# A change to a kernel

A Trainium2 kernel in raw Bass for eight cores. Each change is traced through the code before it is run; then its result is given, and at the end why.

## The reference

~~~python
import jax, jax.numpy as jnp
from jax import lax
import numpy as np
D_MODEL = 1024
BATCH = 8
SEQ = 2048
DEPTH = 1
D_MIX = D_MODEL
RET_WIDTH = D_MIX // 2
POOL_WIDTH = D_MIX - RET_WIDTH
RET_HEADS = 4
RET_HEAD_DIM = RET_WIDTH // RET_HEADS
RET_CHUNK = 128
ROPE_BASE = 10000.0
POOL_WINDOWS = (2, 4, 8, 16)
POOL_GROUPS = len(POOL_WINDOWS)
POOL_GROUP_DIM = POOL_WIDTH // POOL_GROUPS
IN_COLS = 4 * RET_WIDTH + POOL_WIDTH
N_GROUPS = 4
EXPERTS_PER_GROUP = 8
N_EXPERTS = N_GROUPS * EXPERTS_PER_GROUP
TOP_K_INNER = 2
D_EXPERT = 256
ALPHA = (2.0 * DEPTH) ** 0.25
BETA = (8.0 * DEPTH) ** -0.25
LN_EPS = 1e-5
kernel_name = "hymba_retention_pool_hiermoe_deepnorm_adaln"
def _layer_norm(x, w=None, b=None):
    xf = x.astype(jnp.float32)
    mu = jnp.mean(xf, axis=-1, keepdims=True)
    var = jnp.mean(jnp.square(xf - mu), axis=-1, keepdims=True)
    y = (xf - mu) * lax.rsqrt(var + LN_EPS)
    if w is not None:
        y = y * w.astype(jnp.float32) + b.astype(jnp.float32)
    return y.astype(x.dtype)
def _rotary(t, cos, sin):
    t1, t2 = jnp.split(t, 2, axis=-1)
    return jnp.concatenate([t1 * cos - t2 * sin, t1 * sin + t2 * cos], axis=-1)
def _retention(q, k, v):
    B, S, H, Dh = q.shape
    nc = S // RET_CHUNK
    lg = jnp.log1p(-jnp.exp2(-5.0 - jnp.arange(H, dtype=jnp.float32)))
    qc = q.reshape(B, nc, RET_CHUNK, H, Dh)
    kc = k.reshape(B, nc, RET_CHUNK, H, Dh)
    vc = v.reshape(B, nc, RET_CHUNK, H, Dh)
    i = jnp.arange(RET_CHUNK, dtype=jnp.float32)
    rel = i[:, None] - i[None, :]
    dmat = jnp.where(rel[None] >= 0, jnp.exp(jnp.maximum(rel, 0.0)[None] * lg[:, None, None]), 0.0)
    scores = jnp.einsum('bnchd,bnmhd->bnhcm', qc, kc) * dmat[None, None]
    intra = jnp.einsum('bnhcm,bnmhd->bnchd', scores, vc)
    k_decay = jnp.exp((RET_CHUNK - 1.0 - i)[None, :] * lg[:, None])
    kv = jnp.einsum('bnmhd,hm,bnmhe->nbhde', kc, k_decay, vc)
    chunk_decay = jnp.exp(RET_CHUNK * lg)[None, :, None, None]
    def step(state, kv_n):
        return state * chunk_decay + kv_n, state
    _, prev = lax.scan(step, jnp.zeros((B, H, Dh, Dh), jnp.float32), kv)
    q_decay = jnp.exp((i + 1.0)[:, None] * lg[None, :])
    cross = jnp.einsum('bnchd,nbhde,ch->bnche', qc, prev, q_decay)
    return (intra + cross).reshape(B, S, H, Dh)
def _multi_scale_pool(p):
    B, S, _ = p.shape
    pf = p.astype(jnp.float32)
    cs = jnp.concatenate([jnp.zeros((B, 1, POOL_WIDTH), jnp.float32), jnp.cumsum(pf, axis=1)], axis=1)
    t = jnp.arange(S)
    outs = []
    for g, w in enumerate(POOL_WINDOWS):
        lo_c, hi_c = g * POOL_GROUP_DIM, (g + 1) * POOL_GROUP_DIM
        csg = cs[:, :, lo_c:hi_c]
        upper = csg[:, 1:]
        lower = jnp.pad(csg[:, :S - w + 1], ((0, 0), (w - 1, 0), (0, 0)))
        count = jnp.minimum(t + 1, w).astype(jnp.float32)[None, :, None]
        outs.append((upper - lower) / count - pf[:, :, lo_c:hi_c])
    return jnp.stack(outs, axis=2)
def _hier_moe(u, w_group, b_group, w_router, b_router, w1, w3, w2):
    T = u.shape[0]
    gp = jax.nn.softmax((u @ w_group + b_group).astype(jnp.float32), axis=-1)
    g_prob, g_idx = lax.top_k(gp, 1)
    el = (u @ w_router + b_router).astype(jnp.float32).reshape(T, N_GROUPS, EXPERTS_PER_GROUP)
    sel = jnp.take_along_axis(el, g_idx[:, :, None], axis=1)[:, 0]
    top_v, top_i = lax.top_k(sel, TOP_K_INNER)
    cw = g_prob * jax.nn.softmax(top_v, axis=-1)
    within = jnp.einsum('tk,tke->te', cw, jax.nn.one_hot(top_i, EXPERTS_PER_GROUP, dtype=jnp.float32))
    gates = (jax.nn.one_hot(g_idx[:, 0], N_GROUPS, dtype=jnp.float32)[:, :, None] * within[:, None, :]).astype(u.dtype)
    y = jnp.zeros_like(u)
    for grp in range(N_GROUPS):
        h = jax.nn.silu(jnp.einsum('td,edf->tef', u, w1[grp])) * jnp.einsum('td,edf->tef', u, w3[grp])
        h = h * gates[:, grp, :, None]
        y = y + jnp.einsum('tef,efd->td', h, w2[grp])
    return y
def setup_inputs(seed: int = 0) -> dict:
    key = jax.random.key(seed)
    ks = jax.random.split(key, 24)
    D = D_MODEL
    nrm = jax.random.normal
    col_gain = jnp.concatenate([
        jnp.ones((2 * RET_WIDTH,), jnp.float32),
        jnp.full((RET_WIDTH,), BETA, jnp.float32),
        jnp.ones((RET_WIDTH,), jnp.float32),
        jnp.full((POOL_WIDTH,), BETA, jnp.float32),
    ])
    return {
        "x": nrm(ks[0], (BATCH, SEQ, D), jnp.float32),
        "c": nrm(ks[1], (BATCH, D), jnp.float32),
        "positions": jnp.broadcast_to(jnp.arange(SEQ, dtype=jnp.int32), (BATCH, SEQ)),
        "w_ada": nrm(ks[2], (DEPTH, D, 6 * D), jnp.float32) * D ** -0.5,
        "b_ada": 0.02 * nrm(ks[3], (DEPTH, 6 * D), jnp.float32),
        "w_in": nrm(ks[4], (DEPTH, D, IN_COLS), jnp.float32) * D ** -0.5 * col_gain,
        "ret_gn_w": 1.0 + 0.02 * nrm(ks[5], (DEPTH, RET_WIDTH), jnp.float32),
        "w_pool": nrm(ks[6], (DEPTH, POOL_GROUPS, POOL_GROUP_DIM, POOL_GROUP_DIM), jnp.float32) * POOL_GROUP_DIM ** -0.5,
        "pool_scale": 1.0 + 0.02 * nrm(ks[7], (DEPTH, POOL_WIDTH), jnp.float32),
        "w_out": nrm(ks[8], (DEPTH, D_MIX, D), jnp.float32) * D_MIX ** -0.5 * BETA,
        "ln1_w": 1.0 + 0.02 * nrm(ks[9], (DEPTH, D), jnp.float32),
        "ln1_b": 0.02 * nrm(ks[10], (DEPTH, D), jnp.float32),
        "w_group": nrm(ks[11], (DEPTH, D, N_GROUPS), jnp.float32) * D ** -0.5,
        "b_group": 0.01 * nrm(ks[12], (DEPTH, N_GROUPS), jnp.float32),
        "w_router": nrm(ks[13], (DEPTH, D, N_EXPERTS), jnp.float32) * D ** -0.5,
        "b_router": 0.01 * nrm(ks[14], (DEPTH, N_EXPERTS), jnp.float32),
        "w1": nrm(ks[15], (DEPTH, N_GROUPS, EXPERTS_PER_GROUP, D, D_EXPERT), jnp.float32) * D ** -0.5 * BETA,
        "w3": nrm(ks[16], (DEPTH, N_GROUPS, EXPERTS_PER_GROUP, D, D_EXPERT), jnp.float32) * D ** -0.5 * BETA,
        "w2": nrm(ks[17], (DEPTH, N_GROUPS, EXPERTS_PER_GROUP, D_EXPERT, D), jnp.float32) * D_EXPERT ** -0.5 * BETA,
        "ln2_w": 1.0 + 0.02 * nrm(ks[18], (DEPTH, D), jnp.float32),
        "ln2_b": 0.02 * nrm(ks[19], (DEPTH, D), jnp.float32),
    }
def reference(x, c, positions, w_ada, b_ada, w_in, ret_gn_w, w_pool, pool_scale, w_out,
              ln1_w, ln1_b, w_group, b_group, w_router, b_router, w1, w3, w2, ln2_w, ln2_b):
    B, S, D = x.shape
    inv_freq = ROPE_BASE ** (-jnp.arange(0, RET_HEAD_DIM, 2, dtype=jnp.float32) / RET_HEAD_DIM)
    ang = positions.astype(jnp.float32)[..., None] * inv_freq
    cos, sin = jnp.cos(ang)[:, :, None, :], jnp.sin(ang)[:, :, None, :]
    c_act = jax.nn.silu(c)
    for l in range(DEPTH):
        ada = (c_act @ w_ada[l] + b_ada[l])[:, None, :]
        shift1, scale1, gate1, shift2, scale2, gate2 = jnp.split(ada, 6, axis=-1)
        u = _layer_norm(x) * (1.0 + scale1) + shift1
        proj = u @ w_in[l]
        q, k, v, g, p = jnp.split(proj, [RET_WIDTH, 2 * RET_WIDTH, 3 * RET_WIDTH, 4 * RET_WIDTH], axis=-1)
        hs = (B, S, RET_HEADS, RET_HEAD_DIM)
        qr = _rotary(q.reshape(hs).astype(jnp.float32), cos, sin)
        kr = _rotary(k.reshape(hs).astype(jnp.float32), cos, sin) * RET_HEAD_DIM ** -0.5
        r = _retention(qr, kr, v.reshape(hs).astype(jnp.float32))
        r_mu = jnp.mean(r, axis=-1, keepdims=True)
        r_var = jnp.mean(jnp.square(r - r_mu), axis=-1, keepdims=True)
        r = ((r - r_mu) * lax.rsqrt(r_var + LN_EPS)).reshape(B, S, RET_WIDTH) * ret_gn_w[l]
        ret_out = jax.nn.silu(g) * r.astype(x.dtype)
        pooled = _multi_scale_pool(p).astype(x.dtype)
        pool_out = jnp.einsum('bsgc,gcd->bsgd', pooled, w_pool[l]).reshape(B, S, POOL_WIDTH) * pool_scale[l]
        mix = jnp.concatenate([ret_out, pool_out], axis=-1) @ w_out[l]
        x = _layer_norm(ALPHA * x + gate1 * mix, ln1_w[l], ln1_b[l])
        u2 = _layer_norm(x) * (1.0 + scale2) + shift2
        y = _hier_moe(u2.reshape(B * S, D), w_group[l], b_group[l], w_router[l], b_router[l],
                      w1[l], w3[l], w2[l]).reshape(B, S, D)
        x = _layer_norm(ALPHA * x + gate2 * y, ln2_w[l], ln2_b[l])
    return x
~~~

## The kernel

This version passes the check below. Parts that the changes do not touch are left out, as marked.

~~~python
import numpy as np
from contextlib import ExitStack
import concourse.bass as bass
import concourse.mybir as mybir
from concourse.bass_utils import run_bass_kernel_spmd
F32 = mybir.dt.float32
BF16 = mybir.dt.bfloat16
I32 = mybir.dt.int32
ALU = mybir.AluOpType
AF = mybir.ActivationFunctionType
AX = mybir.AxisListType
T = 2048
D = 1024
NT = 16
H = 4
NE = 32
ALPHA = 2.0 ** 0.25
LN_EPS = 1e-5
POOL_WINDOWS = (2, 4, 8, 16)
BIG = 1.0e9
TWO_PI = float(2.0 * np.pi)
CAP = 256
NOV = 15
NU = NE + NOV
# ... lines 25 to 30 stand in the diff
GRAN = 16
DMA_SEMS = {"sp": 24, "pool": 24}
class Prog:
# ... lines 34 to 39 stand in the diff
        self.regs = {}
    def region(self, name, off, n):
        self.reg[name] = (off, n)
    def _keys(self, name):
        r = self.reg.get(name)
        if r is None:
            return (name,)
        return range(r[0] // GRAN, (r[0] + r[1] + GRAN - 1) // GRAN)
    def _add(self, eng, fns, reads, writes, cost, mb, rank):
        if eng in ("act", "dve"):
            pr = [r for r in reads if r.startswith("pb")]
            reads = [r for r in reads if not r.startswith("pb")]
            writes = list(writes) + pr
        i = len(self.ops)
        preds = set()
        for name in reads:
            for k in self._keys(name):
# ... lines 57 to 59 left out
                s[1].append(i)
        for name in writes:
            for k in self._keys(name):
                s = self.state.setdefault(k, [None, []])
                if s[0] is not None:
                    preds.add(s[0])
                preds.update(s[1])
                self.state[k] = [i, []]
        preds.discard(i)
        self.ops.append([eng, fns, preds, cost, mb, rank])
        return i
# ... lines 71 to 79 stand in the diff
            self.bulk.append(i)
        return i
    def schedule(self):
        n = len(self.ops)
        succ = [[] for _ in range(n)]
        left = [0] * n
        for i, o in enumerate(self.ops):
            left[i] = len(o[2])
            for p in o[2]:
                succ[p].append(i)
        lat = {"pe": 0.45, "act": 0.2, "dve": 0.15, "pool": 0.25, "sp": 0.2}
# ... lines 91 to 93 left out
        for i in range(n):
            if not left[i]:
                ready[self.ops[i][0]].append(i)
# ... lines 97 to 100 left out
        while len(order) < n:
            best = None
            for e in ENGS:
# ... lines 104 to 106 left out
                c = min((self.ops[i][5] + i, i) for i in ready[e] if est[i] <= t0 + 0.02)
# ... lines 108 to 111 left out
            order.append(i)
            eng, _, _, cost, mb, _ = self.ops[i]
            self.starts[i] = (t0, cost)
            t0 = max(t0, est[i])
            if mb is None:
                free[e] = t0 + cost
# ... lines 118 to 136 left out
    def emit(self, nc, stack):
# ... lines 138 to 145 left out
        for i in order:
            eng, fns, preds, _, mb, _ = self.ops[i]
            sn = seen[eng]
            waits = {}
            need = [info[p] for p in preds]
            key = None
            if mb is not None:
                key = ("d", eng, nd[eng] % DMA_SEMS[eng])
# ... lines 154 to 168 left out
            if mb is None:
                cnt[eng] += 1
                info[i] = (eng, cnt[eng], dict(sn), len(info))
                streams[eng].append((list(waits.items()), fns, eng))
            else:
                dval[key] = dval.get(key, 0) + 16
                info[i] = (key, dval[key], dict(sn), len(info))
                streams[eng].append((list(waits.items()), fns, key))
        sems = {}
        for e in ENGS:
            sems[e] = stack.enter_context(nc.semaphore("s_" + e))
        for key in dval:
            sems[key] = stack.enter_context(nc.semaphore("d_%s_%d" % (key[1], key[2])))
# ... lines 182 to 204 left out
def _consts():
# ... lines 206 to 215 left out
    invf = (np.concatenate([inv_freq, inv_freq]) / (2 * np.pi))[:, None]
# ... lines 217 to 220 left out
    amat = np.zeros((128, 3, 4, 128), np.float64)
# ... lines 222 to 231 left out
    rcst = np.zeros((128, 288), np.float64)
    rcst[:, 0:128] = np.arange(128)[None, :]
    for k in range(2):
        for n in range(NT):
            rcst[:, 128 + k * NT + n] = k * T + n * 128 + m + 1.0
    rcst[:, 160:192] = 4096 * np.arange(32)[None, :]
    rcst[:, 192:256] = (32 * (np.arange(64) // 2) + np.arange(64) % 2)[None, :]
    rcst[:, 256:271] = np.arange(15)[None, :]
    rcst[:, 271] = m
    rcst[:, 272:279] = (CAP * np.arange(1, 8))[None, :]
    rcst[:, 279:281] = np.arange(2)[None, :]
# ... lines 243 to 246 left out
    small[:, 8:9] = invf
    f = lambda a: np.ascontiguousarray(a.astype(np.float32))
    return dict(rcst=f(rcst), tri=f(tri), ident=f(np.eye(128)), perm=f(perm), mask=f(mask.reshape(128, 512)),
                small=f(small), amat=f(amat.reshape(128, 1536))), cd
# ... lines 251 to 254 left out
def build_nc():
    consts, CD = _consts()
    nc = bass.Bass("TRN2", target_bir_lowering=False)
    def din(name, shape, dt=F32):
        return nc.dram_tensor(name, list(shape), dt, kind="ExternalInput").ap()
    x = din("x", [T, D])
    cols = din("cols", [128, 64])
    pos = din("pos", [1, T], I32)
    w_ada = din("w_ada", [128, 12 * 4096])
    w_in = din("w_in", [128, 5 * 4096])
    w_pool = din("w_pool", [128, 512])
    w_out = din("w_out", [128, 8192])
    ln1w = din("ln1w", [1, D]); ln1b = din("ln1b", [1, D])
    ln2w = din("ln2w", [1, D]); ln2b = din("ln2b", [1, D])
    wr = din("wr", [128, 288]); br = din("br", [1, 36])
    w123 = din("w123", [NE * 128, 6144])
    c_rt = din("rcst", [128, 288]); c_tri = din("tri", [128, 128])
    c_ident = din("ident", [128, 128]); c_perm = din("perm", [128, 128])
# ... lines 273 to 278 stand in the diff
    X, CAT, WO, S0 = 0, 16384, 24576, 28672
    st = ExitStack()
    with st:
        M = st.enter_context(nc.sbuf_tensor("M", [128, 50632], F32))
        RC = st.enter_context(nc.sbuf_tensor("RC", [128, 1552], F32))
        G2 = st.enter_context(nc.sbuf_tensor("G2", [128, 1024], F32))
        pps = [st.enter_context(nc.psum_tensor("pp%d" % i, [128, 1024], F32)) for i in range(4)]
# ... lines 286 to 291 left out
        def B(names, off, ncol, dt=F32, pat=None, **kw):
            for nm in (names if isinstance(names, (list, tuple)) else [names]):
                P.region(nm, off, ncol)
            v = M[:, off:off + ncol]
            if dt != F32:
                v = v.bitcast(dt)
            if pat:
                v = v.rearrange(pat, **kw)
            return v
# ... lines 301 to 305 left out
        def dve(fn, reads, writes, cost, **kw):
            return P.op("dve", fn, reads, writes, cost, **kw)
        def act(fn, reads, writes, cost, **kw):
            return P.op("act", fn, reads, writes, cost, **kw)
        def pe(fns, reads, writes, cost, **kw):
            return P.op("pe", fns, reads, writes, cost, **kw)
        ident = C(128); identb = C(64, BF16); permb = C(64, BF16)
        colsb = C(64)
        ccol, bcol, psc, gnc = colsb[:, 0:8], colsb[:, 8:56], colsb[:, 56:60], colsb[:, 60:64]
        adaCol = C(48); cbf = C(4, BF16); sm = C(16)
        vdec, epsq, invf = sm[:, 0:4], sm[:, 4:8], sm[:, 8:9]
        wr_sb = C(288).rearrange("p (k n) -> p k n", k=8)
        br_b = C(36); stat = C(256); gst_all = C(160); adaT = C(128); rcst = C(288); negh = C(4)
        wsl = {}
        for j, blk in enumerate(WORDER):
            wsl[blk] = B("win%d" % blk, X + j * 2048, 2048, BF16, "p (k n) -> p k n", k=8)
        uTb = [B(["uT%d_%d" % (i, k) for k in range(0)], X + 10240 + i * 2048, 2048, BF16, "p (k t) -> p k t", k=8) for i in range(2)]
        for i in range(2):
            for k in range(8):
                P.region("uT%d_%d" % (i, k), X + 10240 + i * 2048 + k * 256, 256)
        xn = [B("xn%d" % i, X + 14336 + i * 512, 512, BF16) for i in range(4)]
        ada = [B("ada%d" % i, (CAT + i * 2048) if i < 4 else (WO + (i - 4) * 2048), 2048, BF16, "p (k n) -> p k n", k=8) for i in range(6)]
        cat = []
        for t in range(NT):
            cat.append(B([], CAT + t * 512, 512, BF16, "p (k t) -> p k t", k=8))
            P.region("catlo%d" % t, CAT + t * 512, 256)
            P.region("cathi%d" % t, CAT + t * 512 + 256, 256)
        catall = M[:, CAT:CAT + 8192].bitcast(BF16).rearrange("p (n k t) -> p n k t", n=16, k=8)
        wout = B("wout", WO, 4096, BF16, "p (k d) -> p k d", k=8)
        for k in range(8):
            P.region("wout%d" % k, WO + k * 512, 512)
        s_ = S0
        cs_all = B([], s_, 2048); sn_all = B([], s_ + 2048, 2048)
        for b in range(4):
# ... lines 340 to 345 stand in the diff
        pooled = B([], s_ + 8448, 1024, BF16, "p (n g t) -> p n g t", n=4, g=4)
        for i in range(4):
            P.region("pooled%d" % i, s_ + 8448 + i * 256, 256)
        rt1 = [B("rt1%d" % i, s_ + 9472 + i * 512, 512) for i in range(2)]
        rt2 = [B("rt2%d" % i, s_ + 10496 + i * 512, 512) for i in range(2)]
        qb = [B("qb%d" % i, s_ + 11520 + i * 256, 256, BF16) for i in range(2)]
        qT = [B([], s_ + 12032 + i * 2048, 1024, BF16, "p (h t) -> p h t", h=4) for i in range(2)]
        krT = [B([], s_ + 13056 + i * 2048, 1024, BF16, "p (h t) -> p h t", h=4) for i in range(2)]
        for i in range(2):
            for h in range(4):
                P.region("q%d_%d" % (i, h), s_ + 12032 + i * 2048 + h * 256, 256)
                P.region("k%d_%d" % (i, h), s_ + 13056 + i * 2048 + h * 256, 256)
        NV = 6
        vt = [B("v%d" % i, s_ + 16128 + i * 256, 256, BF16) for i in range(NV)]
        kt = [B("kt%d" % i, s_ + 17664 + i * 256, 256, BF16) for i in range(2)]
        S = B("S", s_ + 18176, 512)
        prev = [B("prev%d" % i, s_ + 18688 + i * 256, 256, BF16) for i in range(2)]
        maskT = B("maskT", s_ + 19200, 512, F32, "p (h c) -> p h c", h=4)
        sT = [B("sT%d" % i, s_ + 19712 + i * 256, 256, BF16, "p (h c) -> p h c", h=4) for i in range(2)]
        sg = [B("sg%d" % i, s_ + 20224 + i * 256, 256, BF16) for i in range(2)]
# ... lines 366 to 408 stand in the diff
        act(lambda e: e.activation(out=cs_all, in_=cs_all, func=AF.Sin, scale=TWO_PI), ["cs%d" % b for b in range(4)], ["cs%d" % b for b in range(4)], 1.9)
        def ada_chunk(j):
            sl = j if j < 4 else 4 + j % 2
            bank = 6 + j % 2
            c0 = j * 4
            fns = []
            for i in range(4):
                for k in range(8):
                    fns.append(lambda e, i=i, k=k: e.matmul(pb(bank)[:, i:i + 1], lhsT=ada[sl][:, k, i * 128:(i + 1) * 128], rhs=cbf[:, k:k + 1],
                                                           start=(k == 0), stop=(k == 7)))
            pe(fns, ["cbf", "ada%d" % sl], ["pb%d" % bank], 3.6)
# ... lines 420 to 422 left out
            if addv:
                dve(lambda e: e.tensor_scalar(out=adaCol[:, c0:c0 + 4], in0=adaCol[:, c0:c0 + 4], scalar1=32.0, scalar2=None, op0=ALU.mult),
                    ["adaCol%d" % j], ["adaCol%d" % j], 0.12)
        def gate_row(j0, dst, key, mul):
# ... lines 427 to 435 left out
            act(lambda e: e.activation(out=dst, in_=pp(3), func=AF.Copy, scale=mul), ["pb6", "pb7"], [key], c_act(1024))
        def ln_tail(col0, key, eps, two=False):
            s1, s2, nm, rs = [stat[:, col0 + i:col0 + i + 1] for i in range(4)]
            dve(lambda e: e.tensor_scalar(out=nm, in0=s1, scalar1=-1.0 / 1024.0, scalar2=None, op0=ALU.mult), [key + "s1"], [key + "nm"], 0.13)
            dve(lambda e: e.scalar_tensor_tensor(out=rs, in0=s1, scalar=nm, in1=s2, op0=ALU.mult, op1=ALU.add), [key + "s1", key + "nm", key + "s2"], [key + "rs"], 0.15)
            dve(lambda e: e.tensor_scalar(out=rs, in0=rs, scalar1=1024.0 * eps, scalar2=None, op0=ALU.add), [key + "rs"], [key + "rs"], 0.13)
            P.op("pool", lambda e: e.tensor_tensor(out=rs, in0=rs, in1=negh[:, 0:1], op=ALU.pow), [key + "rs", "negh"], [key + "rs"], 0.65)
# ... lines 443 to 451 stand in the diff
            act(lambda e: e.activation(out=xn[i], in_=xb, func=AF.Copy, accum_out=stat[:, c0:c0 + 1]), [kx], ["xn%d" % i, key + "s1"], 1.25)
            nm, rs = ln_tail(c0, key, LN_EPS)
            dve(lambda e: e.tensor_scalar(out=xn[i], in0=xb, scalar1=nm, scalar2=rs, op0=ALU.add, op1=ALU.mult), [kx, key + "nm", key + "rs"], ["xn%d" % i], 0.81)
        def a1_block(b):
            u = uTb[b % 2]
            for j in range(4):
                bank = j % 2
# ... lines 459 to 471 left out
        def tok_proj(t, blk):
# ... lines 473 to 476 left out
            pe([lambda e, kc=kc: e.matmul(pb(bank), lhsT=u[:, kc, is_], rhs=wsl[blk][:, kc, :], start=(kc == 0), stop=(kc == 7)) for kc in range(8)],
               ["uT%d_%d" % (b % 2, kc) for kc in range(8)] + ["win%d" % blk], ["pb%d" % bank], 1.8)
            return bank
        def p_tile(t):
# ... lines 481 to 485 left out
            for g in range(4):
                gs = slice(g * 128, (g + 1) * 128)
                rhs = amat0[:, g, :] if t == 0 else amat[:, 0, g, :]
                fns.append(lambda e, gs=gs, rhs=rhs: e.matmul(pb(4)[:, gs], lhsT=pc[:, gs], rhs=rhs, start=True, stop=(t == 0)))
# ... lines 490 to 505 left out
        def rot(b, which, h):
# ... lines 507 to 511 left out
            bs = slice(b * 512, (b + 1) * 512)
# ... lines 513 to 518 left out
            dst = (qT if which == 0 else krT)[b % 2]
# ... lines 520 to 525 left out
        def ret_a(t):
# ... lines 527 to 540 left out
            if t < NT - 1:
# ... lines 542 to 544 left out
                dve(lambda e: e.tensor_tensor(out=kt[t % 2].rearrange("p (h d) -> p h d", h=4), in0=pbb(b0)[:, 0:512].rearrange("p (h d) -> p h d", h=4),
                                              in1=vdec.unsqueeze(2).to_broadcast([128, 4, 128]), op=ALU.mult),
                    ["pb%d" % b0, "sm"], ["kt%d" % (t % 2)], 0.69)
# ... lines 548 to 550 left out
                for h in range(4):
                    dve(lambda e, h=h: e.scalar_tensor_tensor(out=S[:, hsl[h]], in0=S[:, hsl[h]], scalar=CD[h], in1=pb(b2)[:, hsl[h]], op0=ALU.mult, op1=ALU.add),
# ... lines 553 to 556 left out
            for h in range(4):
                fns.append(lambda e, h=h: e.matmul(pb(7)[:, hsl[h]], lhsT=sT[t % 2][:, h, :], rhs=v[:, hsl[h]], start=True, stop=False))
                fns.append(lambda e, h=h: e.matmul(pb(7)[:, hsl[h]], lhsT=qr[:, h, is_], rhs=prev[t % 2][:, hsl[h]], start=False, stop=True))
# ... lines 560 to 568 left out
            dve(lambda e: e.tensor_tensor(out=gr, in0=gm.rearrange("p (h two) -> p h two", two=2)[:, :, 1], in1=epsq, op=ALU.add), gms + ["sm"], [gk + "r"], 0.15)
            P.op("pool", lambda e: e.tensor_tensor(out=gr, in0=gr, in1=negh, op=ALU.pow), [gk + "r", "negh"], [gk + "r"], 1.0)
            for h in range(4):
                dve(lambda e, h=h: e.tensor_scalar(out=rn[:, hsl[h]], in0=pb(7)[:, hsl[h]], scalar1=gm[:, 2 * h:2 * h + 1], scalar2=gr[:, h:h + 1],
                                                   op0=ALU.subtract, op1=ALU.mult), ["pb7", gk + "r"] + gms, ["rn"], 0.29)
            dve(lambda e: e.tensor_tensor(out=ro[t % 2], in0=rn, in1=sg[t % 2], op=ALU.mult), ["rn", "sg%d" % (t % 2)], ["ro%d" % (t % 2)], 0.69)
        def ret_b(t):
            hsl = [slice(h * 128, (h + 1) * 128) for h in range(4)]
            b3 = r_bank()
            pe([lambda e, h=h: e.transpose(out=pbb(b3)[:, hsl[h]], in_=ro[t % 2][:, hsl[h]], identity=identb) for h in range(4)],
# ... lines 579 to 605 stand in the diff
                    a1_tile(t + 4)
                if t % 2 == 1 and t < 16:
                    j = 4 + t // 2
                    ada_chunk(j)
                    if j + 2 < 12:
                        ada_load(j + 2)
                if b > 0:
                    v_tile(t - 4)
                    ret_a(t - 4)
                    if t - 5 >= 0:
                        ret_b(t - 5)
            pool_block(b)
# ... lines 618 to 624 stand in the diff
        sc2_b = B("sc2b", S0 + 8192, 1024); sh2_b = B("sh2b", S0 + 9216, 1024)
        junk = B("junk", S0 + 10240, 512, BF16)
        lgt_all = B([], S0 + 10752, 576, F32, "p (n c) -> p n c", n=16)
        for t in range(NT):
            P.region("lgt%d" % t, S0 + 10752 + t * 36, 36)
        P.region("lgt", S0 + 10752, 576)
        def a5_head():
            P.dma("pool", lambda e: e.dma_start(out=wout.rearrange("p k d -> p (k d)"), in_=w_out), writes=["wout"], mb=4.2)
            gate_row(4, gate_b, "gate_b", 1.0)
            for k in range(8):
                if k < 4:
                    dve(lambda e, k=k: e.scalar_tensor_tensor(out=wout[:, k, :], in0=wout[:, k, :], scalar=gnc[:, k:k + 1], in1=gate_b, op0=ALU.mult, op1=ALU.mult),
# ... lines 637 to 657 stand in the diff
                pe([lambda e, kc=kc, hh=hh: e.matmul(pb(2 * mp + hh), lhsT=cat[t][:, kc, :], rhs=wout[:, kc, hh * 512:(hh + 1) * 512],
                                                     start=(kc == 0), stop=(kc == 7)) for kc in range(8)],
                   ["catlo%d" % t, "cathi%d" % t, "wout"], [mk[hh]], 1.8)
# ... lines 661 to 667 stand in the diff
            dve(lambda e: e.scalar_tensor_tensor(out=at, in0=at, scalar=rs, in1=ln1b_b, op0=ALU.mult, op1=ALU.add, accum_out=stat[:, c2:c2 + 1]),
                ["ln1b", k1 + "rs"], [ka, k2 + "s1"], 1.32)
            act(lambda e: e.activation(out=junk, in_=at, func=AF.Square, accum_out=stat[:, c2 + 1:c2 + 2]), [ka], ["junk", k2 + "s2"], 1.25)
            nm2, rs2 = ln_tail(c2, k2, LN_EPS)
            xq = xn2[i]
            kx = "xn2%d" % i
            dve(lambda e: e.scalar_tensor_tensor(out=xq, in0=at, scalar=nm2, in1=sc2_b, op0=ALU.add, op1=ALU.mult), [ka, "sc2b", k2 + "nm"], [kx], 1.24)
            dve(lambda e: e.scalar_tensor_tensor(out=xq, in0=xq, scalar=rs2, in1=sh2_b, op0=ALU.mult, op1=ALU.add), ["sh2b", k2 + "rs"], [kx], 1.24)
            P.dma("pool", lambda e: e.dma_start(out=u2d[t * 128:(t + 1) * 128, :], in_=xq), reads=[kx], writes=["u2d%d" % t], mb=0.5)
            for hf in range(2):
                pe([lambda e, kc=kc: e.transpose(out=pb(2 + kc // 4)[:, (kc % 4) * 128:(kc % 4 + 1) * 128], in_=xq[:, kc * 128:(kc + 1) * 128], identity=ident)
                    for kc in range(hf * 4, hf * 4 + 4)], [kx, "ident"], ["pb%d" % (2 + hf)], 0.8)
            act(lambda e: e.activation(out=u2f[i].rearrange("p k t -> p (k t)"), in_=pp(1), func=AF.Copy), ["pb2", "pb3"], ["u2f%d" % i], c_act(1024))
            pe([lambda e, kc=kc: e.matmul(pb(4)[:, 0:36], lhsT=u2f[i][:, kc, :], rhs=wr_sb[:, kc, :], start=(kc == 0), stop=(kc == 7)) for kc in range(8)],
               ["u2f%d" % i, "wr"], ["pb4"], 2.6)
            dve(lambda e: e.tensor_tensor(out=lgt_all[:, t, :], in0=pb(4)[:, 0:36], in1=br_b, op=ALU.add), ["pb4", "brb"], ["lgt%d" % t], 0.19)
        wbase = [S0 + 12080, S0 + 15152, CAT, CAT + 3072, CAT + 6144, CAT + 9216, S0 + 18224]
        wflat = [B("w%d" % i, o, 3072, BF16) for i, o in enumerate(wbase)]
# ... lines 686 to 688 left out
        ug = [B("ug%d" % i, S0 + i * 512, 512, BF16) for i in range(2 * NUG)]
        IX = S0 + 4096
        gidx = B([], IX, 96, I32); sidx = B([], IX + 96, 96, I32); gslot = B([], IX + 192, 96); widx = B("widx", IX + 288, 16, I32)
        for nm, off in (("gidx", 0), ("sidx", 96), ("gslot", 192)):
            P.region(nm + "sta", IX + off, 64)
            P.region(nm + "ovr", IX + off + 64, 32)
        uTg = [B([], S0 + 4400 + i * 1024, 1024, BF16, "p (k t) -> p k t", k=8) for i in range(2)]
        for i in range(2):
            for a in range(2):
                P.region("uTg%d%d" % (i, a), S0 + 4400 + i * 1024 + a * 512, 512)
        hT = [B("hT%d" % i, S0 + 6448 + i * 256, 256, BF16, "p (c t) -> p c t", c=2) for i in range(2)]
        s_t = [B("s_t%d" % i, S0 + 6960 + i * 512, 512) for i in range(2)]
        yst = [B("yst%d" % i, S0 + 7984 + i * 1024, 1024) for i in range(4)]
        seq = list(range(11))
        rest = list(range(11, NE))
        ov = list(range(NE, NU))
# ... lines 705 to 720 left out
        def sg_(off, ncol, dt=F32):
            v = M[:, Q + off:Q + off + ncol]
            return v.bitcast(dt) if dt != F32 else v
        def onehot(c0, n, table, ps, first, last, cc):
            i = cc % 2
            cs = slice(c0, c0 + 4)
# ... lines 727 to 798 left out
        def slots_out(n, ps, c0, key, off):
# ... lines 800 to 804 left out
            cs = slice(c0, c0 + n)
# ... lines 806 to 814 left out
        def route_over():
# ... lines 816 to 824 left out
            def dw(fn, rd=(), cost=0.6, wr=("rW",)):
                dve(fn, ["rW"] + list(rd), list(wr), cost)
# ... lines 827 to 830 left out
            dm(lambda e: e.tensor_tensor(out=cmp7, in0=totS.unsqueeze(2).to_broadcast([128, 32, 7]),
                                         in1=thr7.unsqueeze(1).to_broadcast([128, 32, 7]), op=ALU.is_gt), ["rcst"], 0.4)
            dm(lambda e: e.tensor_reduce(out=cpad[0][:, 16:48], in_=cmp7, axis=AX.X, op=ALU.add), (), 0.4)
            dm(lambda e: e.tensor_copy(out=ovn, in_=cpad[0][:, 16:48]))
            for i, s in enumerate((1, 2, 4, 8, 16)):
# ... lines 836 to 838 left out
            dm(lambda e: e.tensor_tensor(out=obase, in0=incl, in1=ovn, op=ALU.subtract))
            bo = lambda ap_: ap_.unsqueeze(1).to_broadcast([128, 15, 32])
            i15 = io15.unsqueeze(2).to_broadcast([128, 15, 32])
            dw(lambda e: e.tensor_tensor(out=ow1, in0=i15, in1=bo(obase), op=ALU.is_ge), ["rcst", "rg"])
            dw(lambda e: e.tensor_tensor(out=ow2, in0=i15, in1=bo(incl), op=ALU.is_lt), ["rcst", "rg"])
            dw(lambda e: e.tensor_tensor(out=ow1, in0=ow1, in1=ow2, op=ALU.mult))
            dw(lambda e: e.tensor_tensor(out=ow2, in0=ow1, in1=bo(obase), op=ALU.mult), ["rg"])
            dw(lambda e: e.tensor_reduce(out=wob[:, 0:15], in_=ow2, axis=AX.X, op=ALU.add))
            dw(lambda e: e.tensor_tensor(out=ow1, in0=ow1, in1=bo(ep1), op=ALU.mult), ["rcst"])
            dw(lambda e: e.tensor_reduce(out=weo[:, 0:15], in_=ow1, axis=AX.X, op=ALU.add))
            dw(lambda e: e.tensor_tensor(out=wob[:, 0:15], in0=io15, in1=wob[:, 0:15], op=ALU.subtract), ["rcst"], 0.16)
            dw(lambda e: e.tensor_scalar(out=wz[:, 0:15], in0=weo[:, 0:15], scalar1=16.0, scalar2=-15.0, op0=ALU.mult, op1=ALU.add), (), 0.16)
            dw(lambda e: e.tensor_tensor(out=wob[:, 0:15], in0=wob[:, 0:15], in1=wz[:, 0:15], op=ALU.add), (), 0.16)
            dw(lambda e: e.scalar_tensor_tensor(out=iotaO.rearrange("p (o x) -> p o x", x=2), in0=wob[:, 0:15].unsqueeze(2).to_broadcast([128, 15, 2]), scalar=2.0,
                                                in1=io2.unsqueeze(1).to_broadcast([128, 15, 2]), op0=ALU.mult, op1=ALU.add), ["rcst"], 0.2, ["iotaO"])
            dw(lambda e: e.tensor_scalar(out=wz[:, 0:15], in0=weo[:, 0:15], scalar1=0.5, scalar2=1.0e6, op0=ALU.is_lt, op1=ALU.mult), (), 0.2)
            dw(lambda e: e.tensor_scalar(out=weo[:, 0:15], in0=weo[:, 0:15], scalar1=-1.0, scalar2=128.0, op0=ALU.add, op1=ALU.mult), (), 0.2)
            dw(lambda e: e.scalar_tensor_tensor(out=weo[:, 0:15], in0=weo[:, 0:15], scalar=pcol, in1=wz[:, 0:15], op0=ALU.add, op1=ALU.add), ["rcst"], 0.2)
            dve(lambda e: e.tensor_copy(out=widx[:, 0:15], in_=weo[:, 0:15]), ["rW"], ["widx"], 0.2)
            for c in range(8):
                onehot(c * 4, NHO, iotaO, 7, c == 0, c == 7, c)
            slots_out(NHO, 7, 64, "ovr", S0 + 9264)
        def load_w(s):
            if s >= NU:
# ... lines 863 to 877 stand in the diff
            a5(2 * i + 1)
        ret_b(15)
        for s in range(2):
            load_w(s)
        route_head()
        route_group(0)
        for t in range(8, NT):
# ... lines 885 to 896 left out
        slots_out(NHI, 5, 0, "sta", S0 + 9008)
        for i in range(2 * NUG):
            P.op("pool", lambda e, i=i: e.memset(ug[i], 0.0), [], ["ug%d" % i], 0.4)
        def gather(s):
# ... lines 901 to 903 left out
            for tt in range(2):
                b_ = (s % NUG) * 2 + tt
                col = u * 2 + tt
                P.dma("pool", lambda e, b_=b_, col=col: e.indirect_dma_start(
                    out=ug[b_], out_offset=None, in_=u2d, in_offset=bass.IndirectOffsetOnAxis(ap=gidx[:, col:col + 1], axis=0),
                    bounds_check=P.regs["bt"], oob_is_err=False),
                    reads=["gidx" + ("sta" if u < NE else "ovr")] + ["u2d%d" % n for n in range(NT)], writes=["ug%d" % b_], mb=0.15, cost=1.05)
# ... lines 911 to 926 left out
        def stage1(s):
            sl = s % NSLOT
# ... lines 929 to 936 left out
        def stage2(s):
            sl = s % NSLOT
            pr = s % 2
            u = seq[s]
            for tt in range(2):
# ... lines 942 to 951 left out
                P.dma("pool", lambda e, yb=yb, col=col: e.indirect_dma_start(
                    out=ytok, out_offset=bass.IndirectOffsetOnAxis(ap=sidx[:, col:col + 1], axis=0), in_=yst[yb], in_offset=None,
                    bounds_check=P.regs["by"], oob_is_err=False),
                    reads=["sidx" + ("sta" if u < NE else "ovr"), "yst%d" % yb], writes=["ytok_%d_%d" % (s, tt)], mb=0.3, cost=1.05)
# ... lines 956 to 977 left out
        for n in range(NT):
            P.dma("pool", lambda e, n=n: e.dma_start(out=acc[n], in_=ytok[n * 128:(n + 1) * 128, :], accum_op=ALU.add),
                  reads=ally, writes=["acc%d" % n])
        for n in range(NT):
# ... lines 982 to 985 left out
            k1 = "F%d" % n
# ... lines 987 to 999 left out
def kernel(x, c, positions, w_ada, b_ada, w_in, ret_gn_w, w_pool, pool_scale, w_out,
# ... lines 1001 to 1010 left out
    shared = dict(
        w_ada=f(rows(w_ada[0], 12)).reshape(128, 12 * 4096), w_in=f(win).reshape(128, 5 * 4096),
        w_pool=f(np.asarray(w_pool[0]).transpose(1, 0, 2)).reshape(128, 512),
        w_out=f(np.asarray(w_out[0]).reshape(8, 128, D).transpose(1, 0, 2)).reshape(128, 8192),
        ln1w=f(ln1_w[0])[None, :], ln1b=f(ln1_b[0])[None, :], ln2w=f(ln2_w[0])[None, :], ln2b=f(ln2_b[0])[None, :],
        wr=f(np.concatenate([np.asarray(w_router[0]), np.asarray(w_group[0])], axis=1).reshape(8, 128, 36).transpose(1, 0, 2)).reshape(128, 288),
        br=f(np.concatenate([np.asarray(b_router[0]), np.asarray(b_group[0])]))[None, :],
        w123=f(np.concatenate([
# ... lines 1019 to 1035 left out
~~~

## The check

Each version is built for the chip and then run in the instruction-level simulator with its race detector on. The run must end, and the outputs must be finite and agree with the reference within bounds. A version can fail by a data race, a semaphore race, a deadlock, NaN or inf, wrong values, a read of memory that it has not written, or a refusal by the build. The simulator fills memory that was never written with NaN and refuses most reads of bytes that still belong to an earlier tile.

## Change 1, to the kernel above

~~~diff
--- before.py
+++ after.py
@@ -25,6 +25,7 @@
 NHI = 64
 NHO = 2 * NOV
 NSLOT = 7
+STAGED = [u for u in range(6, NE) if u % 3][:16]
 NUG = 4
 WORDER = (4, 1, 0, 2, 3)
 ENGS = ("pe", "act", "dve", "pool", "sp")
@@ -34,6 +35,7 @@
     def __init__(self):
         self.ops = []
         self.bulk = []
+        self.stg = []
         self.reg = {}
         self.state = {}
         self.bounds = []
@@ -71,9 +73,10 @@
     def op(self, eng, fn, reads=(), writes=(), cost=0.3, rank=0.0):
         fns = fn if isinstance(fn, list) else [fn]
         return self._add(eng, fns, reads, writes, cost, None, rank)
-    def dma(self, eng, fn, reads=(), writes=(), mb=0.5, cost=None, rank=0.0, chain=0):
+    def dma(self, eng, fn, reads=(), writes=(), mb=0.5, cost=None, rank=0.0, chain=0, after=()):
         c = cost if cost is not None else (0.45 if eng == "sp" else 0.7)
         i = self._add(eng, [fn], reads, writes, c, mb, rank)
+        self.ops[i][2].update(after)
         if chain:
             if len(self.bulk) >= chain:
                 self.ops[i][2].add(self.bulk[-chain])
@@ -273,6 +276,7 @@
     c_mask = din("mask", [128, 512]); c_small = din("small", [128, 16]); c_amat = din("amat", [128, 1536])
     out = nc.dram_tensor("out", [T, D], F32, kind="ExternalOutput").ap()
     u2d = nc.dram_tensor("u2d", [T, D], BF16, kind="Internal").ap()
+    wbf = nc.dram_tensor("wbf", [len(STAGED) * 128, 6144], BF16, kind="Internal").ap()
     ytok = nc.dram_tensor("ytok", [2 * T, D], F32, kind="Internal").ap()
     P = Prog()
     P.bounds += [("bw", NE * 128 - 1), ("bt", T - 1), ("by", 2 * T - 1)]
@@ -340,6 +344,7 @@
             P.region("cs%d" % b, s_ + b * 512, 512)
             P.region("sn%d" % b, s_ + 2048 + b * 512, 512)
         xin = [B("xin%d" % i, s_ + 4096 + i * 1024, 1024) for i in range(2)]
+        xie = [B("xie%d" % i, s_ + 12032 + i * 1024, 1024) for i in range(4)]
         amat = B("amat", s_ + 6144, 1024, F32, "p (k g t) -> p k g t", k=2, g=4)
         wpool = B("wpool", s_ + 7168, 256, BF16, "p (g d) -> p g d", g=4)
         ptok = [B("ptok%d" % i, s_ + 7424 + i * 512, 512) for i in range(2)]
@@ -366,43 +371,50 @@
         ro = [B("ro%d" % i, s_ + 20736 + i * 256, 256, BF16) for i in range(2)]
         rn = B("rn", s_ + 21248, 512)
         amat0 = B("amat0", s_ + 21248, 512, F32, "p (g t) -> p g t", g=4)
-        permf = B("permf", s_ + 11520, 128)
-        t_posi = B("posi", s_ + 9472, 512, I32); t_posf = B("posf", s_ + 9984, 512)
+        t_posi = B("posi", s_ + 9472, 512, I32)
         t_rr = B("rr", s_ + 10496, 512); t_nf = B("nf", s_ + 11008, 512)
         gate_b = G2[:, 0:1024]
         def ada_load(j):
             sl = j if j < 4 else 4 + j % 2
-            P.dma("pool", lambda e: e.dma_start(out=ada[sl].rearrange("p k n -> p (k n)"), in_=w_ada[:, j * 4096:(j + 1) * 4096]),
+            P.dma("pool", lambda e: e.dma_start(out=ada[sl].rearrange("p k n -> p (k n)"), in_=w_ada[:, j * 4096:(j + 1) * 4096], max_dma_last_dim=1024),
                   writes=["ada%d" % sl], mb=2.0, chain=2)
         def win_load(blk):
             j = WORDER.index(blk)
-            P.dma("pool", lambda e: e.dma_start(out=wsl[blk].rearrange("p k n -> p (k n)"), in_=w_in[:, j * 4096:(j + 1) * 4096]),
+            P.dma("pool", lambda e: e.dma_start(out=wsl[blk].rearrange("p k n -> p (k n)"), in_=w_in[:, j * 4096:(j + 1) * 4096], max_dma_last_dim=1024),
                   writes=["win%d" % blk], mb=2.0, chain=2)
+        def x_buf(t):
+            return (xie[t], "xie%d" % t) if t < 4 else (xin[t % 2], "xin%d" % (t % 2))
         def x_load(t):
-            P.dma("sp", lambda e: e.dma_start(out=xin[t % 2], in_=x[t * 128:(t + 1) * 128, :]), writes=["xin%d" % (t % 2)])
+            xb, kx = x_buf(t)
+            P.dma("sp", lambda e: e.dma_start(out=xb, in_=x[t * 128:(t + 1) * 128, :]), writes=[kx])
         P.op("pool", lambda e: e.memset(negh, -0.5), [], ["negh"], 0.1)
         P.dma("sp", lambda e: e.dma_start(out=colsb, in_=cols), writes=["colsb"], mb=0.03)
-        for j in range(4):
+        for j in (0, 2):
             ada_load(j)
         P.dma("sp", lambda e: e.dma_start(out=ident, in_=c_ident), writes=["ident"], mb=0.06)
         P.dma("sp", lambda e: e.dma_start(out=sm, in_=c_small), writes=["sm"], mb=0.01)
         P.op("act", lambda e: e.activation(out=cbf, in_=ccol, func=AF.Silu), ["colsb"], ["cbf"], 1.5)
         dve(lambda e: e.tensor_copy(out=identb, in_=ident), ["ident"], ["identb"], 0.23)
+        for t in range(4):
+            x_load(t)
+        ada_load(1)
+        ada_load(3)
+        early = P.bulk[-1]
         win_load(4)
-        win_load(2)
+        posi = cs_all.bitcast(I32)
+        P.dma("sp", lambda e: e.dma_start(out=posi, in_=pos.partition_broadcast(128)), writes=["cs%d" % b for b in range(4)], mb=1.0)
         for b in range(4):
             bs = slice(b * 512, (b + 1) * 512)
-            P.dma("sp", lambda e, bs=bs: e.dma_start(out=t_posi, in_=pos[:, bs].partition_broadcast(128)), writes=["posi"], mb=0.25)
-            dve(lambda e: e.tensor_copy(out=t_posf, in_=t_posi), ["posi"], ["posf"], 0.43)
-            for dst, key, off in ((sn_all, "sn%d" % b, 0.0), (cs_all, "cs%d" % b, 0.25)):
+            dve(lambda e, bs=bs: e.tensor_copy(out=sn_all[:, bs], in_=posi[:, bs]), ["cs%d" % b], ["sn%d" % b], 0.43)
+            for dst, key, off in ((cs_all, "cs%d" % b, 0.25), (sn_all, "sn%d" % b, 0.0)):
                 d_ = dst[:, bs]
-                dve(lambda e, off=off: e.tensor_scalar(out=t_rr, in0=t_posf, scalar1=invf[:, 0:1], scalar2=off, op0=ALU.mult, op1=ALU.add),
-                    ["posf", "sm"], ["rr"], 0.49)
-                dve(lambda e: e.tensor_copy(out=t_posi, in_=t_rr), ["rr", "posf"], ["posi"], 0.43)
+                dve(lambda e, off=off, bs=bs: e.tensor_scalar(out=t_rr, in0=sn_all[:, bs], scalar1=invf[:, 0:1], scalar2=off, op0=ALU.mult, op1=ALU.add),
+                    ["sn%d" % b, "sm"], ["rr"], 0.49)
+                dve(lambda e: e.tensor_copy(out=t_posi, in_=t_rr), ["rr"], ["posi"], 0.43)
                 dve(lambda e: e.tensor_copy(out=t_nf, in_=t_posi), ["posi"], ["nf"], 0.43)
-                dve(lambda e: e.tensor_tensor(out=t_rr, in0=t_rr, in1=t_nf, op=ALU.subtract), ["rr", "nf"], ["rr"], 0.69)
+                dve(lambda e: e.tensor_tensor(out=t_rr, in0=t_rr, in1=t_nf, op=ALU.subtract), ["nf"], ["rr"], 0.69)
                 dve(lambda e: e.tensor_single_scalar(out=t_nf, in_=t_rr, scalar=0.5, op=ALU.is_gt), ["rr"], ["nf"], 0.43)
-                dve(lambda e: e.tensor_tensor(out=t_rr, in0=t_rr, in1=t_nf, op=ALU.subtract), ["rr", "nf"], ["rr"], 0.69)
+                dve(lambda e: e.tensor_tensor(out=t_rr, in0=t_rr, in1=t_nf, op=ALU.subtract), ["nf"], ["rr"], 0.69)
                 dve(lambda e: e.tensor_single_scalar(out=t_nf, in_=t_rr, scalar=-0.5, op=ALU.is_lt), ["rr"], ["nf"], 0.43)
                 dve(lambda e, d_=d_: e.tensor_tensor(out=d_, in0=t_rr, in1=t_nf, op=ALU.add), ["rr", "nf"], [key], 0.69)
         act(lambda e: e.activation(out=sn_all, in_=sn_all, func=AF.Sin, scale=TWO_PI), ["sn%d" % b for b in range(4)], ["sn%d" % b for b in range(4)], 3.2)
@@ -443,9 +455,9 @@
             return nm, rs
         def a1_tile(t):
             i = t % 4
-            xb = xin[t % 2]
-            kx = "xin%d" % (t % 2)
-            x_load(t)
+            xb, kx = x_buf(t)
+            if t >= 4:
+                x_load(t)
             c0 = (t % 16) * 4
             key = "A%d" % t
             act(lambda e: e.activation(out=xn[i], in_=xb, func=AF.Square, accum_out=stat[:, c0 + 1:c0 + 2]), [kx], ["xn%d" % i, key + "s2"], 1.25)
@@ -579,27 +591,41 @@
                ["ro%d" % (t % 2), "identb"], ["pb%d" % b3], 0.5)
             act(lambda e: e.activation(out=cat[t][:, 0:4, :], in_=pbb(b3)[:, 0:512].rearrange("p (h t) -> p h t", h=4), func=AF.Copy),
                 ["pb%d" % b3], ["catlo%d" % t], 0.62)
-        for j in range(4):
+        for j in (0, 2, 1, 3):
             ada_chunk(j)
         for t in range(4):
             a1_tile(t)
-        P.dma("sp", lambda e: e.dma_start(out=amat0, in_=c_amat[:, 0:512]), writes=["amat0"], mb=0.25)
-        P.dma("sp", lambda e: e.dma_start(out=amat.rearrange("p k g t -> p (k g t)"), in_=c_amat[:, 512:1536]), writes=["amat"], mb=0.5)
-        P.dma("pool", lambda e: e.dma_start(out=wpool.rearrange("p g d -> p (g d)"), in_=w_pool), writes=["wpool"], mb=0.25)
+        late = [P.bulk[2]]
+        P.dma("pool", lambda e: e.dma_start(out=permb, in_=c_perm), writes=["permb"], mb=0.06)
+        P.dma("pool", lambda e: e.dma_start(out=wpool.rearrange("p g d -> p (g d)"), in_=w_pool), writes=["wpool"], mb=0.25, after=late)
+        P.dma("sp", lambda e: e.dma_start(out=amat0, in_=c_amat[:, 0:512]), writes=["amat0"], mb=0.25, after=late)
+        P.dma("sp", lambda e: e.dma_start(out=amat.rearrange("p k g t -> p (k g t)"), in_=c_amat[:, 512:1536]), writes=["amat"], mb=0.5, after=late)
         a1_block(0)
         win_load(1)
         win_load(0)
+        win_load(2)
         win_load(3)
-        P.dma("sp", lambda e: e.dma_start(out=permf, in_=c_perm), writes=["permf"], mb=0.06)
-        dve(lambda e: e.tensor_copy(out=permb, in_=permf), ["permf"], ["permb"], 0.23)
-        P.dma("sp", lambda e: e.dma_start(out=maskT.rearrange("p h c -> p (h c)"), in_=c_mask), writes=["maskT"], mb=0.25)
+        lastw = [P.bulk[-2]]
+        P.dma("sp", lambda e: e.dma_start(out=maskT.rearrange("p h c -> p (h c)"), in_=c_mask), writes=["maskT"], mb=0.25, after=[early])
         P.op("pool", lambda e: e.memset(S, 0.0), [], ["S"], 0.5)
         ada_load(4)
         ada_load(5)
+        gate = [0]
+        def stage_w(after):
+            i = len(P.stg)
+            if i >= len(STAGED):
+                return
+            u = STAGED[i]
+            P.stg.append(P.dma("pool", lambda e: e.dma_start(out=wbf[i * 128:(i + 1) * 128, :], in_=w123[u * 128:(u + 1) * 128, :], max_dma_last_dim=1024), writes=["wb%d" % u], mb=4.2, after=after))
+            if i:
+                P.ops[P.stg[-1]][2].add(P.stg[-2])
         for b in range(4):
             for i in range(4):
                 t = b * 4 + i
+                if t >= 4:
+                    stage_w([gate[0]])
                 p_tile(t)
+                gate[0] = len(P.ops) - 1
                 rot(b, 1, i)
                 rot(b, 0, i)
                 if b < 3:
@@ -618,7 +644,7 @@
             if b < 3:
                 a1_block(b + 1)
         acc = [B("acc%d" % t, X + t * 1024, 1024) for t in range(NT)]
-        xin2 = [B("xin2%d" % i, S0 + i * 1024, 1024) for i in range(2)]
+        xin2 = [B("xin2%d" % i, o, 1024) for i, o in enumerate((S0, S0 + 1024, X + 14336, X + 15360))]
         xn2 = [B("xn2%d" % i, S0 + 2048 + i * 1024, 1024) for i in range(2)]
         u2f = [B("u2f%d" % i, S0 + 4096 + i * 1024, 1024, F32, "p (k t) -> p k t", k=8) for i in range(2)]
         ln1w_b = B("ln1w", S0 + 6144, 1024); ln1b_b = B("ln1b", S0 + 7168, 1024)
@@ -637,21 +663,21 @@
                         ["gate_b", "colsb"], ["wout%d" % k], 1.2)
                 else:
                     dve(lambda e, k=k: e.tensor_tensor(out=wout[:, k, :], in0=wout[:, k, :], in1=gate_b, op=ALU.mult), ["gate_b"], ["wout%d" % k], 1.2)
-            P.dma("sp", lambda e: e.dma_start(out=ln1w_b, in_=ln1w.partition_broadcast(128)), writes=["ln1w"])
-            P.dma("sp", lambda e: e.dma_start(out=ln1b_b, in_=ln1b.partition_broadcast(128)), writes=["ln1b"])
+            P.dma("sp", lambda e: e.dma_start(out=ln1w_b, in_=ln1w.partition_broadcast(128)), writes=["ln1w"], after=lastw)
+            P.dma("sp", lambda e: e.dma_start(out=ln1b_b, in_=ln1b.partition_broadcast(128)), writes=["ln1b"], after=lastw)
             act(lambda e: e.activation(out=ln1w_b, in_=ln1w_b, func=AF.Copy, scale=32.0), ["ln1w"], ["ln1w"], c_act(1024))
             gate_row(8, sc2_b, "sc2b", 1.0)
             gate_row(6, sh2_b, "sh2b", 1.0)
             gate_row(10, gate_b, "gate_b", 1.0 / ALPHA)
-            P.dma("sp", lambda e: e.dma_start(out=rcst, in_=c_rt), writes=["rcst"], mb=0.13)
-            P.dma("sp", lambda e: e.dma_start(out=wr_sb.rearrange("p k n -> p (k n)"), in_=wr), writes=["wr"], mb=0.15)
-            P.dma("sp", lambda e: e.dma_start(out=br_b, in_=br.partition_broadcast(128)), writes=["brb"], mb=0.02)
+            P.dma("sp", lambda e: e.dma_start(out=rcst, in_=c_rt), writes=["rcst"], mb=0.13, after=lastw)
+            P.dma("sp", lambda e: e.dma_start(out=wr_sb.rearrange("p k n -> p (k n)"), in_=wr), writes=["wr"], mb=0.15, after=lastw)
+            P.dma("sp", lambda e: e.dma_start(out=br_b, in_=br.partition_broadcast(128)), writes=["brb"], mb=0.02, after=lastw)
         def a5(t):
             i = t % 2
-            xb = xin2[i]
+            xb = xin2[t % 4]
             at = acc[t]
             ka = "acc%d" % t
-            P.dma("sp", lambda e: e.dma_start(out=xb, in_=x[t * 128:(t + 1) * 128, :]), writes=["xin2%d" % i])
+            P.dma("sp", lambda e: e.dma_start(out=xb, in_=x[t * 128:(t + 1) * 128, :]), writes=["xin2%d" % (t % 4)])
             mp = 3 if (t >= 8 and t % 2) else 0
             mk = ["pb%d" % (2 * mp), "pb%d" % (2 * mp + 1)]
             for hh in range(2):
@@ -661,7 +687,7 @@
             c1, c2 = 64 + t * 4, 128 + t * 4
             k1, k2 = "L%d" % t, "M%d" % t
             dve(lambda e: e.scalar_tensor_tensor(out=at, in0=xb, scalar=ALPHA, in1=pp(mp), op0=ALU.mult, op1=ALU.add, accum_out=stat[:, c1:c1 + 1]),
-                ["xin2%d" % i] + mk, [ka, k1 + "s1"], 1.32)
+                ["xin2%d" % (t % 4)] + mk, [ka, k1 + "s1"], 1.32)
             act(lambda e: e.activation(out=junk, in_=at, func=AF.Square, accum_out=stat[:, c1 + 1:c1 + 2]), [ka], ["junk", k1 + "s2"], 1.25)
             nm, rs = ln_tail(c1, k1, LN_EPS)
             dve(lambda e: e.scalar_tensor_tensor(out=at, in0=at, scalar=nm, in1=ln1w_b, op0=ALU.add, op1=ALU.mult), ["ln1w", k1 + "nm"], [ka], 1.24)
@@ -863,15 +889,20 @@
                 return
             u = seq[s]
             sl = s % NSLOT
-            if u < NE:
-                P.dma("pool", lambda e: e.dma_start(out=wflat[sl], in_=w123[u * 128:(u + 1) * 128, :]), writes=["w%d" % sl], mb=3.1)
+            if u in STAGED:
+                i = STAGED.index(u)
+                P.dma("sp", lambda e: e.dma_start(out=wflat[sl], in_=wbf[i * 128:(i + 1) * 128, :]), reads=["wb%d" % u], writes=["w%d" % sl], mb=1.6)
+            elif u < NE:
+                P.dma("pool", lambda e: e.dma_start(out=wflat[sl], in_=w123[u * 128:(u + 1) * 128, :], max_dma_last_dim=1024), writes=["w%d" % sl], mb=3.1)
             else:
                 P.dma("pool", lambda e: e.indirect_dma_start(
                     out=wflat[sl], out_offset=None, in_=w123, in_offset=bass.IndirectOffsetOnAxis(ap=widx[:, u - NE:u - NE + 1], axis=0),
                     bounds_check=P.regs["bw"], oob_is_err=False), reads=["widx"], writes=["w%d" % sl], mb=0.6, cost=1.05)
         a5_head()
         for i in range(4):
+            stage_w([gate[0]])
             v_tile(12 + i)
+            gate[0] = len(P.ops) - 1
             ret_a(12 + i)
             ret_b(11 + i)
             a5(2 * i)
~~~

### Trace

1. Hunks in order.
   - `STAGED` names 16 experts, and `P.stg` and `dma(..., after=())` are added.
   - `wbf` is a new DRAM tensor [2048, 6144] bf16.
   - `xie0..3` sit at s_+12032, 1024 columns each. `permf` and `t_posf` are removed.
   - `max_dma_last_dim=1024` is set on the pool loads of `w_ada`, `w_in` and (indirect branch apart) `w123`. x loads go through `x_buf`, and ada loads run 0, 2, 1, 3.
   - Positions land once in `cs_all` viewed as I32, and `sn_all` holds their float form.
   - `permb` is loaded by a pool DMA. `late`, `early` and `lastw` are extra predecessors.
   - `stage_w` copies w123 rows to `wbf`.
   - `xin2` grows to four buffers, two of them at X+14336 and X+15360.
   - `load_w` reads `wbf` on sp for staged experts.

2. `STAGED` count. From 6 to 31, the values with u % 3 nonzero are 7, 8, 10, 11, 13, 14, 16, 17, 19, 20, 22, 23, 25, 26, 28, 29, 31, which is 17. The slice keeps 16, ending at 29. `wbf` has 16*128 = 2048 rows, so i=15 covers rows 1920..2047, inside the tensor.

3. `after`. `_add` stores the set `preds` in the op list, and `self.ops[i][2].update(after)` changes that same set before `schedule` counts `len(o[2])`. Can an edge point forward and close a cycle? `P.bulk[2]` is the third chained load (ada 1), `early` is ada 3, `gate[0]` is `len(P.ops) - 1` at an earlier moment, and `P.stg[-2]` is an earlier stage copy. Every edge runs from a lower index to a higher one, so the graph stays acyclic. `emit` takes `info[p] for p in preds`, and every predecessor comes earlier in `order`.

4. `xie`. It spans s_+12032..16128, which is exactly `qT`/`krT` of both parities; `v0` starts at 16128. The four sp loads write `xie0..3`, and `a1_tile(0..3)` reads them under `kx` in the two activations and the final dve op. Does rot(0) overwrite x too soon? The "q0_h"/"k0_h" regions are registered over the same 16-column keys, so their writers take those readers as predecessors through `preds.update(s[1])`. Tile 4 uses `xin0` with `if t >= 4: x_load(t)`, so every tile is loaded once: 0..3 at the top, 4..15 inside `a1_tile`.

5. Positions. The DMA writes keys cs0..cs3, all 2048 columns. For b=0, the copy reads `posi[:, bs]` under "cs0" and writes "sn0". The cos pass then computes `t_rr` from `sn_all[:, bs]` and finally writes `cs_all[:, bs]`; its integer positions were already consumed, and that write follows the copy by the "cs0" reader edge. The sin pass comes second and reads sn0 before its last op overwrites it. Reversing the order of the two passes is what keeps the float positions alive. For b=3 the columns are 1536..2047, also disjoint from the earlier blocks. The shape [1, T] broadcast to [128, 2048] has the same form as the `ln1w` load.

6. Reads dropped from lists. `t_rr = t_rr - t_nf` now lists only "nf" as a read but writes "rr". A write adds the last writer (`preds.add(s[0])`) and the readers, so the read-after-write edge to the previous "rr" op remains. The conversion `t_posi <- t_rr` keeps "rr". The old "posf" read there ordered it after the copy into `t_posf`, a buffer that no longer exists.

7. `permb`. The destination is bf16 and the source F32 in DRAM. The Trainium skill's DMA page ties casting to the GpSimd queue, and this DMA is issued on "pool". It writes the name "permb", formerly written by the dve copy. The read lines in `rot` are left out; the key name is unchanged.

8. Ada order. Chunks 0 and 2 share bank 6, and 1 and 3 share bank 7. Would chunk 2 overwrite bank 6 before chunk 0 is evacuated? dve/act reads of "pb" names become writes in `_add`, and the pe writes "pb6", so the later chunk waits. Each load still fills its own slot for j<4.

9. `stage_w` calls. t=4..15 gives 12 calls, and the later `for i in range(4)` gives 4, for 16 in total. The first trip (t=4) writes rows 0..127 from expert 7; the middle one (t=10) has i=6 and u=16; the last has i=15 and u=29. `i` and `u` are locals of each call, so the lambdas bind correctly. F32 to bf16 is again on pool, DRAM to DRAM. The write name is "wb%d" % u.

10. `load_w`. For u=7, `STAGED.index` gives 0, rows 0..127, read by sp, with `reads=["wb7"]`. The DRAM write is therefore ordered by its completion semaphore before the sp load. Both sides are bf16, 6144 elements against 3072 F32 columns, so no cast falls on the hardware queue. Overflow units (u >= 32) are not in `STAGED` and reach the indirect branch. All stage calls are recorded before the first `load_w`, so the name has its writer.

11. `xin2`. Buffers 2 and 3 at X+14336 and X+15360 overlap `xn0..3`, and also acc14 (X+14*1024) and acc15. `xin22` is first loaded in `a5(2)`, and its region keys catch the earlier `xn` accesses. Does acc14 destroy an input? `a5(14)` uses `xin2[2]`, which is exactly `acc[14]`: the dve op reads and writes the same addresses element for element, with the matmul result as its second input from PSUM. `a5(15)` matches `xin2[3]` with acc15 in the same way. The last earlier users are tiles 10 and 11, whose reads precede the new loads by region keys. Nothing reloads x after tile 15, so acc14 and acc15 survive. A misalignment would have been fatal; the bases agree exactly.

12. `lastw`. After loads 4, 1, 0, 2, 3 it is `P.bulk[-2]`, the block 2 load, so it adds only a delay. The ln1 buffers keep their region predecessors.

13. Builder items. `max_dma_last_dim=1024` divides 4096 and 6144 evenly; whether the builder takes this argument cannot be seen here, and the Trainium skill does not say. The semaphore rotation in `emit` is partly left out. The new DMAs use the same `_add` path and keys.

14. Weighing. No fault was found on any printed path. The riskiest access is the x load into `xin2[2]`/`xin2[3]` over acc14/acc15, closed by `xb = xin2[t % 4]` meeting `at = acc[t]` at equal offsets, with the shared region keys ordering the rest. Next is the `wbf` round trip, closed by `reads=["wb%d" % u]`. The remaining risk is the unseen argument and descriptor handling in the builder. The forecast is a pass.

Verdict before the run: it passes the check (chance of passing: 86 in 100).

### Result

The version passed the check. It also gave the right result on a Trainium2 chip.

## Why change 1 passed

A near version produced NaN or inf:

~~~text
NonfiniteError: wbf has 786432 nan elements, 100%
~~~

From that version to this one:

~~~diff
--- before.py
+++ after.py
@@ -26,5 +26,5 @@
 NHO = 2 * NOV
 NSLOT = 7
-STAGED = [u for u in range(6, NE) if u % 3]
+STAGED = [u for u in range(6, NE) if u % 3][:16]
 NUG = 4
 WORDER = (4, 1, 0, 2, 3)
~~~

The change could most easily have broken in the DRAM round trip through `wbf`. An expert in `STAGED` is read back from `wbf` by `load_w`, so `stage_w` must first have written its rows.

`stage_w` writes one expert per call, and its call sites are fixed. The `if t >= 4` site gives 12 calls (t = 4 to 15) and the final `for i in range(4)` gives 4, 16 in all. From 6 to 31, 17 numbers are not multiples of 3. The slice `[:16]` drops the last, 31, so list length and call count agree.

The near version lacks the slice. Expert 31 is then entry 16 and `wbf` has 17*128 rows. The guard `if i >= len(STAGED)` never fires, and no 17th call exists. `load_w` still takes the staged branch for 31 and reads rows 2048 to 2175, which nothing wrote. That block has 128*6144 = 786432 elements, the exact count in the message, and 100% fits an entirely unwritten block.

In this version expert 31 takes the direct `w123` load. The deciding rule comes from the code and the stated check: memory never written holds NaN. The `reads=["wb%d" % u]` entry orders a read only after a write that was recorded; for 31 there was none.

The trace in hindsight. The forecast was right. Steps 2 and 9 decided it together: 17 candidates cut to 16, against 12 + 4 = 16 calls, the last with i=15 and u=29. Step 10 adds that all writers are recorded before the first `load_w`.

The weighing in step 14 names the `acc14`/`acc15` overlap as riskiest and the `wbf` trip second, though closed by ordering; the near run broke on coverage, which step 9 had counted.

Step 13 left the acceptance of `max_dma_last_dim` open, and the result settles it. Steps 3, 8 and 10 lean partly on left-out lines of `schedule`, `emit` or `ada_chunk`, and step 7 on the unseen reads in `rot`; the check and the chip run raised nothing there.

To carry over. When a change stages data through a DRAM buffer by calls spread over existing loops, count the calls against the length of the list that the reader tests. A dependency name orders a read only if some call records the write.
